# A change to a kernel

A Trainium2 kernel in raw Bass. Each change is traced through the code before it is run; then its result is given, and at the end why.

## The inputs

From the reference program:

~~~python
D_MODEL = 1024
BATCH = 1
SEQ = 512
DEPTH = 2
CTX_LEN = 256
GRID_W = 64
D_MIX = D_MODEL
W_ATTN = D_MIX // 4
W_FOURIER = D_MIX // 4
W_CONV = D_MIX // 4
W_POOL = D_MIX // 4
HEAD_DIM = 64
N_Q_HEADS = W_ATTN // HEAD_DIM
N_KV_HEADS = 2
Q_PER_KV = N_Q_HEADS // N_KV_HEADS
N_FOURIER_HEADS = 4
FOURIER_HEAD_DIM = W_FOURIER // N_FOURIER_HEADS
CONV_WIDTH = 31
POOL_WINDOWS = (2, 4, 8, 16)
POOL_GROUP = W_POOL // len(POOL_WINDOWS)
D_FF = -(-(8 * D_MODEL) // (3 * 256)) * 256
ROPE_THETA = 10000.0
Q_BLOCK = 128
EPS = 1e-6
ATTN_SCALE = HEAD_DIM ** -0.5
OFF_Q = 0
OFF_K = OFF_Q + N_Q_HEADS * HEAD_DIM
OFF_V = OFF_K + N_KV_HEADS * HEAD_DIM
OFF_F = OFF_V + N_KV_HEADS * HEAD_DIM
OFF_C = OFF_F + W_FOURIER
OFF_P = OFF_C + 2 * W_CONV
D_IN = OFF_P + W_POOL
RET_HEADS = 8
RET_DK = 64
RET_DV = 128
RET_CHUNK = 128
CONV_W = 1024
CONV_K = 3
MLA_HEADS = 8
MLA_NOPE = 128
MLA_ROPE = 64
MLA_DV = 128
Q_LORA = 384
KV_LORA = 256
ATTN_BLOCK = 128
ROPE_BASE = 10000.0
def setup_inputs(seed=0):
    out = dict(first_inputs(seed))
    for name, value in second_inputs(seed + 1).items():
        if name != "x":
            out[name + "_2"] = value
    return out
def setup_inputs(seed=0):
    import zlib
    import numpy as np
    out = dict(_drawn_inputs(seed))
    spreads = {}
    factors = {'g_norm1': 3.294,
     'q_norm_g': 8.0,
     'k_norm_g': 8.0,
     'conv_dw_b': 4.54,
     'conv_ln_g': 6.771,
     'conv_ln_b': 6.039,
     'pool_scale': 5.072,
     'post_norm_2': 3.716,
     'even_conv_b_2': 30.727,
     'ret_gn_2': 6.412,
     'q_a_norm_2': 8.0,
     'kv_a_norm_2': 4.925}
    for name, (base, spread) in spreads.items():
        noise = np.random.default_rng([zlib.crc32(name.encode()), seed]).standard_normal(out[name].shape)
        drawn = base * np.exp(spread * noise) if base else spread * noise
        out[name] = __import__('jax').numpy.asarray(drawn.astype(out[name].dtype))
    for name, factor in factors.items():
        out[name] = (out[name] * factor).astype(out[name].dtype)
    return out
~~~

## The kernel

This version passes the check below. Parts that the changes do not touch are left out, as marked.

~~~python
from contextlib import ExitStack
import numpy as np
import concourse.bass as bass
from concourse import mybir
F32 = mybir.dt.float32
F32R = mybir.dt.float32r
BF16 = mybir.dt.bfloat16
I32 = mybir.dt.int32
ALU = mybir.AluOpType
ACT = mybir.ActivationFunctionType
AX = mybir.AxisListType
P = 128
NX, NC = 512, 256
NT = NX + NC
DC = 8
FH = 11
EPS = 1e-6
RING = 4
# ... lines 19 to 31 left out
        self.name, self.kc, self.n, self.j0, self.at = name, kc, n, j0, at
# ... lines 33 to 48 left out
GEMM = {g.name: g for g in GEMMS}
def bank_table():
    bank, rank, b, used = [], [], 1, [0, 0]
    for g in GEMMS:
        for p in range(g.n):
            if (g.name[:3], p) in (("win", 0), ("win", 12), ("wou", 0)):
                b = int(p == 0 and g.name[:3] == "win")
            used[b] += 1
            bank.append(b)
            rank.append(used[b])
# ... lines 59 to 77 stand in the diff
ORDER = ring_order()
def mods_done(k):
    return 2 * (k + 1 - MOD_PE)
PAR = {}
def _par_layout():
    at = 0
# ... lines 84 to 93 left out
        at += w
    return at
NPAR = _par_layout()
CON = {}
# ... lines 98 to 104 stand in the diff
NCON = _con_layout()
def wait(eng, sem, value):
    if value > 0:
        eng.wait_ge(sem, value)
# ... lines 109 to 143 left out
def mix_order(l):
    order, ends = [], pair_ends(l)
# ... lines 146 to 165 left out
OPS, _at = {}, 0
for _name, _n in (("win0", 8), ("mix0", mix_ops(0)), ("fin00", 8), ("win1", 8), ("mix1", mix_ops(1)),
                  ("fin10", 8), ("eqk", 8), ("eg", 8), ("econv", 8), ("oin", 8), ("latent", 5), ("attn", 8), ("end", 0)):
    OPS[_name] = _at
    _at += _n
def build_program(nc, d):
    stack = ExitStack()
    with stack:
        base = nc.sbuf_base
        top = [(base + 63) // 64 * 64]
        def at(name, shape, dt, offset):
            return nc.alloc_sbuf_tensor_at(name, [P, shape], dt, offset=offset)
        def sb(name, width, dt=F32):
            t = at(name, width, dt, top[0])
            top[0] += (width * 4 + 63) // 64 * 64
            return t
        X = sb("resid", DC * NT)[:, :].rearrange("p (c t) -> p c t", c=DC)
        scratch_hi = top[0]
        XH = sb("operand_hi", DC * NT, F32R)[:, :].rearrange("p (c t) -> p c t", c=DC)
        scratch_lo = top[0]
        XL = sb("operand_lo", DC * NT, F32R)[:, :].rearrange("p (c t) -> p c t", c=DC)
        ring = [sb(f"ring{s}", FH * P) for s in range(RING)]
        whi = [sb(f"whi{s}", FH * P, F32R) for s in range(2)]
        wlo = [sb(f"wlo{s}", FH * P, F32R) for s in range(2)]
        par = sb("par", NPAR)
        con = sb("con", NCON)
        cosT, sinT = sb("cosT", NX), sb("sinT", NX)
# ... lines 193 to 199 stand in the diff
        def pa(name):
            a, w = PAR[name]
            return par[:, a:a + w]
        def co(name):
            a, w = CON[name]
            return con[:, a:a + w]
# ... lines 206 to 210 left out
        PR = projf[:, :].rearrange("p (c t) -> p c t", c=6)
# ... lines 212 to 221 left out
        wf = smallw[:, 0:512].rearrange("p (k m) -> p k m", k=2)
        wpw = smallw[:, 512:1024].rearrange("p (k m) -> p k m", k=2)
        wpl = smallw[:, 1024:1280].rearrange("p (k m) -> p k m", k=2)
        zone = top[0] = max(top[0], region + 24 * NX * 4)
# ... lines 226 to 231 stand in the diff
            at(f"dft{4 + s}", 512, F32, scratch_hi + 2 * NT * 4 + 2048 * s) for s in range(2)]
        LN = (glu[:, 0, :], glu[:, 1, :], W[6], W[6])
        modw = [at("modw0", DC * P, F32, region), at("modw1", DC * P, F32, region + 7 * NT * 4),
                at("modw2", DC * P, F32, pool_at), at("modw3", DC * P, F32, zone + 6 * NT * 4), at("modw4", DC * P, F32, rope_tables)]
# ... lines 236 to 242 left out
        QK = sb("ret_qk", 8 * NX)[:, :].rearrange("p (c t) -> p c t", c=8)
        VE = sb("ret_v", 4 * 1024)[:, :].rearrange("p (b f) -> p b f", b=4)
# ... lines 245 to 278 left out
        def ps(name, width):
            return stack.enter_context(nc.psum_tensor(name, [P, width], F32))
        F, S = ps("prod0", 1024), ps("prod1", 2048)
        G = [F, S[:, 0:1024]]
        M0, M1, MM = S[:, 1024:2048], ps("misc1", 512), ps("misc2", 512)
        def sem(name):
            return stack.enter_context(nc.semaphore(name))
        ring_landed = [sem(f"ring_landed{s}") for s in range(RING)]
# ... lines 287 to 297 stand in the diff
        t_ready, operand, operand_lo, odd_lo = sem("t_ready"), sem("operand"), sem("operand_lo"), sem("odd_lo")
        resid_ready = sem("resid_ready")
        conv_tick, dve_step, act_step = sem("conv_tick"), sem("dve_step"), sem("act_step")
        ft_ready, ft_copied, dft_landed, dft_used, fy_copied = (
            sem("ft_ready"), sem("ft_copied"), [sem(f"dft_landed{s}") for s in range(6)], sem("dft_used"), sem("fy_copied"))
        pair_scores, pair_negmax, pair_exp, pair_probs, pair_turned, pair_copied, pair_weighed = (
            sem("pair_scores"), sem("pair_negmax"), sem("pair_exp"), sem("pair_probs"), sem("pair_turned"), sem("pair_copied"),
            sem("pair_weighed"))
        mp_ready, rb_ready, turned, turn_copied = sem("mp_ready"), sem("rb_ready"), sem("turned"), sem("turn_copied")
        qk_normed, rot_ready, rope_done = sem("qk_normed"), sem("rot_ready"), sem("rope_done")
        scores_ready, negmax_ready, exp_done = sem("scores_ready"), sem("negmax_ready"), sem("exp_done")
# ... lines 309 to 315 left out
        def landed(eng, what):
            r = PLACE[what]
            eng.wait_ge(ring_landed[r % RING], 16 * (r // RING + 1))
# ... lines 319 to 322 left out
        def win_width(l, p):
            return NT if l == 0 or p in (6, 7, 8) else NX
        def score_bank(i, ahead):
            return G[i % 2] if ahead == 1 else G[i % 2][:, NX * (i // 2 % 2):NX * (i // 2 % 2) + NX]
        def ret_bank(step, a):
            return (M0[:, 512:1024], MM[:, 0:512])[a] if step == 1 else (F[:, 512:1024], S[:, 512:1024])[a]
# ... lines 329 to 337 stand in the diff
                kind, i = ORDER[r - RING]
# ... lines 339 to 345 stand in the diff
                r = PLACE["mod", k]
                slot(r)
                sp.dma_start(ring[r % RING][:, 0:DC * P], d["wmod"][k]).then_inc(ring_landed[r % RING], 16)
            def load_panel(j):
                r, g = PLACE["panel", j], next(g for g in GEMMS if j < g.j0 + g.n)
                slot(r)
                sp.dma_start(ring[r % RING][:, 0:g.kc * P], d[f"w{g.kc}"][g.at + j - g.j0]).then_inc(ring_landed[r % RING], 16)
            def load_own_mod(k):
                own = (k - MOD_RING) % 4 if k < MOD_WOUT else 4
                if k > MOD_WOUT:
                    sp.wait_ge(mod_step, mods_done(k - 1))
                elif k == MOD_WOUT:
                    sp.wait_ge(rope_done, 4)
# ... lines 359 to 373 stand in the diff
                        for tb in range(6 - 2 * l):
                            sp.dma_start(dft[tb][:, :], d["dftx"][tb] if tb < 4 else d["dftc"][tb - 4]).then_inc(dft_landed[tb], 16)
                if j == GEMM["wout0"].j0 + 3:
                    sp.wait_ge(operand_lo, OPS["mix0"] + mix_order(0)["pool", 1, 0] + 1)
# ... lines 378 to 385 left out
                    load_own_mod(own)
            for c in range(DC):
                sp.wait_ge(resid_ready, DC + c + 1)
                sp.dma_start(d["out"][:, c, :], X[:, c, 0:NX]).then_inc(out_landed, 16)
# ... lines 390 to 399 stand in the diff
                    pool.wait_ge(operand, OPS[name] + c + 1)
                    nc.gpsimd.tensor_tensor(XL[:, c, 0:width], W[4 + c % 4][:, 0:width], XH[:, c, 0:width].bitcast(F32),
                                            ALU.subtract).then_inc(odd_lo, 1)
            for g in GEMMS:
# ... lines 404 to 412 left out
                    nc.gpsimd.tensor_tensor(wlo[j % 2][:, 0:w], ring[PLACE["panel", j] % RING][:, 0:w],
                                            whi[j % 2][:, 0:w].bitcast(F32), ALU.subtract).then_inc(lo_ready, 1)
        @block.tensor
        def _(pe):
            n = dict(sq=0, inst=0, rope=0, unit=0, turn=0, added=0, direct=0, spread=0, fy=0)
            def panel(name, p, high, low, width, first, stop, order=range(FH), ready=None):
                g = GEMM[name]
                j = g.j0 + p
                b, v = BANK[j], j % 2
                if first == 0:
                    pe.wait_ge(lo_ready, j + 1)
                    wait(pe, bank_free[b], RANK[j] - 1)
                for i in range(first, stop):
                    k = order[i]
                    if ready is not None:
                        ready(k)
                    for q, (w, a) in enumerate(((whi, high(k)), (whi, low(k)), (wlo, high(k)))):
                        for t0, tn in [s for s in SEGS if s[0] < width]:
                            mm = pe.matmul(G[b][:, t0:t0 + tn], w[v][:, k * P:(k + 1) * P], a[:, t0:t0 + tn],
                                           start=(i == 0 and q == 0), stop=(i == g.kc - 1 and q == 2))
                if stop == g.kc:
                    mm.then_inc(panel_done, 1)
            def big(name, high, low, width, ready=0, after=None, hidden=0, begin=0, panels=None):
                g = GEMM[name]
                def first_ready(k):
                    if name in MODULATED and k % 2:
                        pe.wait_ge(odd_lo, DC // 2 * MODULATED.index(name) + k // 2 + 1)
                    elif hidden:
                        pe.wait_ge(h_lo, hidden - FH + k + 1)
                    else:
                        wait(pe, operand_lo, ready + k + 1)
                for p in range(begin, g.n if panels is None else panels):
                    panel(name, p, high, low, width(p) if callable(width) else width, 0, g.kc, ready=None if p else first_ready)
                    if after is not None:
                        after(p)
            xh, xl = (lambda k: XH[:, k, :]), (lambda k: XL[:, k, :])
            def sum_squares(nchunks, width, sq_tiles, by_head=False, total=None, out=None, gap=0):
                out = MM if out is None else out
                h, nb = (2, width // P) if by_head else (1, width // P)
                sel = co("half") if by_head else ones[:, 0:1]
                wait(pe, sd_ready, n["inst"])
                if total is not None:
                    n["added"] += DC - 1
                    pe.wait_ge(square_added, n["added"])
                for c in range(nchunks):
                    if total is None:
                        n["direct"] += 1
                        pe.wait_ge(sq_ready, n["direct"])
                    square = sq_tiles[n["sq"] % 2] if total is None else total
                    for tb in range(nb):
                        t = tb * P + (gap if tb > 3 else 0)
                        mm = pe.matmul(out[:, h * tb:h * tb + h], square[:, t:t + P], sel,
                                       start=(c == 0 and tb == 0), stop=(c == nchunks - 1 and tb == nb - 1),
                                       skip_group_check=True)
                    mm.then_inc(sq_used, 1)
                    n["sq"] += 1
                n["inst"] += 1
            def spread_roots(width, sq_tiles, free=None):
                pe.wait_ge(rs_ready, n["spread"] + 1)
                if free is not None:
                    free()
                r = sq_tiles[2 + n["spread"] % 2]
                for tb in range(width // P):
                    mm = pe.transpose(M0[:, tb * P:(tb + 1) * P], r[:, tb * P:(tb + 1) * P], ident)
                mm.then_inc(rb_ready, 1)
                n["spread"] += 1
            def rms(nchunks, width, sq_tiles, by_head=False, free=None, total=None):
                sum_squares(nchunks, width, sq_tiles, by_head, total)
                spread_roots(width, sq_tiles, free)
# ... lines 482 to 530 left out
            def mixers(l):
# ... lines 532 to 619 left out
                def scores(i):
                    h, q0, nq, k0, nk = pairs[i]
                    wait(pe, pair_exp, 2 * (before + i))
                    for qb in range(nq):
                        for c0 in range(0, nk, NX):
                            cn = min(NX, nk - c0)
                            for a in range(2):
                                rows, o = slice(64 * a, 64 * a + 64), 1024 * a + nk * qb + c0
                                mm = pe.matmul(S[:, o:o + cn], PR[rows, 2 + h // 2, q0 + P * qb:q0 + P * qb + P],
                                               PR[rows, 4 + h // 2, k0 + c0:k0 + c0 + cn], start=True, stop=True)
                    mm.then_inc(pair_scores, 1)
                def turn_probs(i, c):
                    at = chunk_base(l, i) + c
                    qb, first = pieces(pairs[i])[c]
# ... lines 634 to 636 left out
                    for q in range(4):
                        t = qb * pairs[i][4] + (first + q // 2) * P
                        mm = pe.transpose(M1[:, q * P:(q + 1) * P], W[2 * (i % 2) + q % 2][:, t:t + P], ident)
                    mm.then_inc(pair_turned, 1)
                def weigh(i, c):
                    h, q0, nq, k0, nk = pairs[i]
                    at = chunk_base(l, i) + c
                    qb, first = pieces(pairs[i])[c]
# ... lines 645 to 647 left out
                    for q in range(4):
                        kb, a, t = k0 // P + first + q // 2, q % 2, q0 % NX + P * qb
                        mm = pe.matmul(MM[64 * a:64 * a + 64, t:t + P],
# ... lines 651 to 654 left out
                def wout(p, first, stop):
                    def ready(k):
                        if k in (0, 1):
                            pe.wait_ge(operand_lo, ops + mix_ops(l) - (0 if k else 2 - l))
# ... lines 659 to 674 left out
                            weigh(i, c - 1)
                        between(i, c)
                    weigh(i, c)
                pe.wait_ge(pair_exp, 2 * (before + len(pairs)))
# ... lines 679 to 697 stand in the diff
                        sum_squares(1, win_width(l, p - 1), W, True)
                    if 2 <= p - 4 <= 5:
                        spread_roots(win_width(l, p - 2), W, lambda: wait(pe, qk_normed, 4 * l + p - 6))
                    if 2 <= p - 5 <= 5:
                        pe.wait_ge(qk_normed, 4 * l + p - 6)
                        rotate(PR[:, p - 5, 0:NX], co("perm1"))
# ... lines 704 to 710 stand in the diff
                for half in range(2):
                    big(f"fin{l}{half}", xh, xl, width, ready=OPS[f"fin{l}0"])
                    big(f"fout{l}{half}", lambda k: HH[:, k, :], lambda k: HL[:, k, :], width, hidden=FH * (2 * l + half + 1))
            rms(1, NX, W, total=fh)
            def turn_value(name, j, half=None):
                freed(pe, j)
                turn((vfD if name == "ov" else vfE)[j % 2], NX // P, lambda: wait(pe, turn_copied, n["turn"] - (half is None)), half)
# ... lines 718 to 721 left out
            def ret_scores_step(pair, step):
# ... lines 723 to 727 left out
                for jb, c0, cn in RET_STEPS[step]:
                    o = c0 - RET_STEPS[step][0][1]
                    for a in range(2):
                        part = slice(64 * a, 64 * a + 64)
                        mm = pe.matmul(ret_bank(step, a)[:, o:o + cn], QK[part, 4 + pair, jb * P:(jb + 1) * P],
                                       QK[part, pair, jb * P:NX], start=True, stop=True)
                mm.then_inc(ret_scores, 1)
            def ret_weigh(h):
# ... lines 736 to 741 left out
                for q, (jb, c0, cn) in enumerate(steps):
                    mm = pe.matmul(M1[:, jb * P:NX], VE[:, jb, h * P:(h + 1) * P], scT[h % 2][:, c0:c0 + cn],
# ... lines 744 to 795 left out
            big("ov", lambda k: LKH[:, k, :], lambda k: LKL[:, k, :], NX,
                after=lambda p: turn_value("ov", GEMM["ov"].j0 + p - 1) if p else None)
# ... lines 798 to 800 left out
            def score2(unit, o):
                h, q0, _, nk = unit
                part = slice(64 * (h % 2), 64 * (h % 2) + 64)
# ... lines 804 to 811 left out
        def _(act):
            n = dict(sq=0, added=0, inst=0, mp=0, t=0, unit=0, turn=0, fy=0)
            eps = co("eps")
# ... lines 815 to 833 left out
            def rms(sources, width, Wt, ready):
                for c, src in enumerate(sources):
                    ready(c)
                    wait(act, sq_used, n["sq"] - 1)
                    nc.scalar.activation(Wt[n["sq"] % 2][:, 0:width], src, ACT.Square).then_inc(sq_ready, 1)
                    n["sq"] += 1
            def square(c, src, width, tile, total, ready):
                ready(c)
                if c > 1:
                    act.wait_ge(square_added, n["added"])
                nc.scalar.activation((total if c == 0 else tile)[:, 0:width], src, ACT.Square).then_inc(square_ready, 1)
                n["added"] += c > 0
                n["sq"] += c == DC - 1
            def root(width, dim, heads=1, source=None):
                source = MM if source is None else source
                act.wait_ge(sq_used, n["sq"])
                wait(act, rs_ready, n["inst"] - 1)
                k, a = heads * width // P, 12 * (n["inst"] % 2)
# ... lines 852 to 862 stand in the diff
                    for dst in (XH[:, c, :], W[4 + c % 4][:, :])[:1 + c % 2]:
                        for s, (t0, tn) in enumerate([s for s in SEGS if s[0] < width]):
                            m = 2 * ((24 if which else 0) + c) + s
# ... lines 866 to 871 stand in the diff
                    n["t"] += 1
                    nc.scalar.activation(dst[:, c, 0:NX], Wt[6 + c % 2][:, 0:NX], ACT.Copy).then_inc(operand, 1)
            def mix_out(src, dst, scale=None):
                act.wait_ge(mp_ready, n["mp"] + 1)
                n["mp"] += 1
                if scale is None:
                    nc.scalar.activation(dst, src, ACT.Copy).then_inc(operand, 1)
                else:
                    nc.scalar.activation(dst, src, ACT.Copy, scale=scale).then_inc(operand, 1)
# ... lines 881 to 909 left out
            def mixers(l, win_out):
                width, segs = tok(l)
                pairs, ends, nb, fb, before = pairs1(l), pair_ends(l), width // P, 6 * l, 10 * l
                wide = ACC_W if l == 0 else NX
                def between(i, c):
                    for step in BETWEEN[l].get((i, c), []):
                        kind = step[0]
# ... lines 917 to 955 left out
                def end(i):
                    if i in ends:
                        h, q0, qn = ends[i]
                        act.wait_ge(pair_weighed, chunk_base(l, i + 1))
                        nc.scalar.activation(XH[:, h // 2, q0:q0 + qn], MM[:, 0:qn], ACT.Copy).then_inc(operand, 1)
                exps(0)
                for i in range(len(pairs)):
                    between(i, "a")
                    end(i - 1)
                    for c in range(len(pieces(pairs[i]))):
                        at = chunk_base(l, i) + c
                        act.wait_ge(pair_turned, at + 1)
                        wait(act, pair_weighed, at - 2)
                        nc.scalar.activation(probs_t[at % 3][:, :], M1[:, :], ACT.Copy).then_inc(pair_copied, 1)
                        between(i, c)
# ... lines 971 to 986 stand in the diff
                act.dma_start(smallw[:, :], d["small"][l]).then_inc(small_landed, 16)
                def win_out(p, src, free, l=l, segs=segs):
                    tw = win_width(l, p)
# ... lines 990 to 996 left out
                    elif p != 8:
                        ins = nc.scalar.activation(PR[:, (p - 2) if p < 8 else (p - 9), 0:tw], src[:, 0:tw], ACT.Copy)
                    else:
# ... lines 1000 to 1005 stand in the diff
                        tw = win_width(l, p)
                        rms([PR[:, p - 2, 0:tw]], tw, W, lambda _: freed(act, GEMM[f"win{l}"].j0 + p))
                    if p == 10:
                        n["turn"] += 1
                        act.wait_ge(turned, n["turn"])
                        nc.scalar.activation(vtok[:, 0:NT], M0[:, 0:NT], ACT.Copy).then_inc(turn_copied, 1)
# ... lines 1012 to 1046 left out
            def by_token(dst, p, half=None):
                act.wait_ge(turned, n["turn"] + 1)
                half = 512 * (n["turn"] % 2) if half is None else half
# ... lines 1050 to 1146 left out
        def _(dve):
            n = dict(inst=0, step=0, rope=0, unit=0, squared=0, added=0, spread=0, op=0, conv=0, tap=0)
            def link(ins):
                n["step"] += 1
                ins.then_inc(dve_step, 1)
                dve.wait_ge(dve_step, n["step"])
# ... lines 1153 to 1175 left out
                nc.vector.tensor_tensor(wlo[j % 2][:, 0:w], ring[PLACE["panel", j] % RING][:, 0:w], whi[j % 2][:, 0:w].bitcast(F32),
                                        ALU.subtract).then_inc(lo_ready, 1)
# ... lines 1178 to 1180 left out
            def low_operand(dst, src, hi, scale=None):
                dve.wait_ge(operand, n["op"] + 1)
                if scale is None:
                    ins = nc.vector.tensor_tensor(dst, src, hi.bitcast(F32), ALU.subtract)
                else:
# ... lines 1186 to 1192 stand in the diff
                ws = [s for s in SEGS if s[0] < width]
                def low(c):
                    dve.wait_ge(operand, ops + c + 1)
                    for s, (t0, tn) in enumerate(ws):
                        m = 2 * ((24 if which else 0) + c) + s
                        ins = nc.vector.scalar_tensor_tensor(XL[:, c, t0:t0 + tn], W[4 + c % 4][:, t0:t0 + tn],
                                                             pa(f"mod{l}")[:, m:m + 1],
# ... lines 1200 to 1205 stand in the diff
                        dve.wait_ge(operand_lo, ops + c - 2)
                    for s, (t0, tn) in enumerate(ws):
                        a = 16 * which + 8 * s + c
                        ins = nc.vector.scalar_tensor_tensor(W[4 + c % 4][:, t0:t0 + tn], X[:, c, t0:t0 + tn], afac[:, a:a + 1],
                                                             r[:, t0:t0 + tn], ALU.mult, ALU.mult)
                    ins.then_inc(t_ready, 1)
                    if c % 2:
                        low(c - 1)
                n["op"] += DC
# ... lines 1215 to 1237 left out
            def modulate(k, w):
                wait(dve, mod_step, mods_done(k - 1))
                for s in range(2):
                    col = par[:, PAR["mod0"][0] + 2 * k + s:PAR["mod0"][0] + 2 * k + s + 1]
                    nc.vector.tensor_tensor_reduce((junk, w)[s][:, 0:DC * P], w[:, 0:DC * P], silu_c[:, 1024 * s:1024 * (s + 1)],
                                                   1.0, col, ALU.mult, ALU.add, col).then_inc(mod_step, 1)
            def ring_mod(k):
                landed(dve, ("mod", k))
                modulate(k, ring[PLACE["mod", k] % RING])
# ... lines 1247 to 1250 left out
            def modulation(l, which):
                m3 = pa(f"mod{l}").rearrange("p (m s) -> p m s", s=2)
                for s in range(2):
                    ins = nc.vector.scalar_tensor_tensor(afac[:, 16 * which + 8 * s:16 * which + 8 * s + 8],
                                                         m3[:, 8 + 24 * which:16 + 24 * which, s], 1.0,
                                                         pa(("g1", "g2")[which] + str(l)), ALU.add, ALU.mult)
                link(ins)
# ... lines 1258 to 1278 left out
                    link(nc.vector.tensor_scalar(ang, ang, co("inv"), None, ALU.mult))
# ... lines 1280 to 1319 left out
            def mixers(l, beside, behind):
# ... lines 1321 to 1323 left out
                def between(i, c):
                    for step in BETWEEN[l].get((i, c), []):
                        kind = step[0]
# ... lines 1327 to 1368 left out
                for i in range(len(pairs)):
# ... lines 1370 to 1372 left out
                    between(i, "a")
                    end(i - 1)
                    beside(i)
                    for c in range(3):
# ... lines 1377 to 1398 stand in the diff
                        nc.vector.memset(glu[:, c, a:b_], 0.0)
                    for a, b_ in ((0, POOLPAD), (PP_AT[0] + NX, PP_AT[1]), (PP_AT[1] + NC, PP_W)):
                        ins = nc.vector.memset(pp[:, c, a:b_], 0.0)
                    if l == 1:
# ... lines 1403 to 1415 stand in the diff
                    if tap == 0:
                        ins = nc.vector.tensor_scalar(o, glu[:, c, 0:wide], w, par[:, dwba + c:dwba + c + 1], ALU.mult, ALU.add)
                    else:
                        dve.wait_ge(conv_tick, ticks[c])
                        ins = nc.vector.scalar_tensor_tensor(o, glu[:, c, tap:tap + wide], w, o, ALU.mult, ALU.add)
# ... lines 1421 to 1423 left out
                def conv_taps(stop, alone=(13, 10)[l]):
                    while n["tap"] < stop:
                        t = n["tap"] - alone
                        if t < 0:
                            conv_tap(0, n["tap"])
                        elif t < 2 * (CONV - alone):
                            conv_tap(t % 2, alone * (1 - t % 2) + t // 2)
                        else:
                            conv_tap(1, n["tap"] - CONV)
                        n["tap"] += 1
                n["tap"] = 0
                for c in range(2):
# ... lines 1436 to 1438 left out
                    for s, (t0, tn) in enumerate(segs):
                        ins = nc.vector.tensor_tensor(glu[:, c, GLU_AT[s]:GLU_AT[s] + tn], G[b][:, t0:t0 + tn],
                                                      acc[:, c, t0:t0 + tn], ALU.mult)
# ... lines 1442 to 1453 stand in the diff
                        c, tw = p - 4, win_width(l, p - 2)
                        r = inverted(tw)
                        nc.vector.scalar_tensor_tensor(PR[:, c, 0:tw], PR[:, c, 0:tw], pa(f"qg{l}" if c < 4 else f"kg{l}"), r,
# ... lines 1457 to 1463 stand in the diff
                    e = PP_W
                    if part == 0:
                        link(nc.vector.tensor_tensor(pA[:, 1:e], u[:, 0:e - 1], u[:, 1:e], ALU.add))
# ... lines 1467 to 1476 left out
                    for s, (t0, tn) in enumerate(segs):
                        a = PP_AT[s]
                        for side, q in enumerate((a, a + tn - 8)):
                            tab = co("edge")[:, 16 * c + 8 * side:16 * c + 8 * side + 8]
                            ins = nc.vector.tensor_tensor(pB[:, q:q + 8], pB[:, q:q + 8], tab, ALU.mult)
                    link(ins)
                    for s, (t0, tn) in enumerate(segs):
                        a = PP_AT[s]
                        ins = nc.vector.scalar_tensor_tensor(pp[:, c, a:a + tn], pB[:, a:a + tn], co("invw")[:, c:c + 1],
# ... lines 1486 to 1496 stand in the diff
                def beside_wout(p, g=GEMM[f"wout{l}"]):
                    for k in ((1, 2), (3, 4), (5, 6), (7,), (8,), (9,), (10, 11), ())[p]:
                        own_mod(MOD_RING + k)
# ... lines 1500 to 1504 left out
                if l == 0:
                    dve.wait_ge(mod_step, mods_done(39))
# ... lines 1507 to 1646 left out
def panel(w, cols):
    w = np.asarray(w)[:, cols]
    return w.reshape(-1, P, P).transpose(1, 0, 2).reshape(P, -1)
# ... lines 1650 to 1663 left out
        for half in range(2):
# ... lines 1665 to 1687 left out
def parameters(inp):
    par = np.zeros((P, NPAR), np.float32)
    def put(name, v):
        a, w = PAR[name]
        par[:, a:a + w] = v
# ... lines 1693 to 1711 left out
def constants():
    con = np.zeros((P, NCON), np.float64)
    def put(name, v):
        a, w = CON[name]
        con[:, a:a + w] = v
# ... lines 1717 to 1726 left out
    win = np.array([2, 4, 8, 16])[np.stack([i // 64, 2 + i // 64], axis=1)]
    put("invw", 1.0 / win)
    edge = np.ones((P, 2, 2, 8))
    for c in range(2):
        for q in range(8):
            w = win[:, c]
            edge[:, c, 0, q] = w / np.minimum(w, q + w // 2)
            edge[:, c, 1, q] = w / np.minimum(w, 8 - q + w // 2)
# ... lines 1735 to 1740 stand in the diff
    out = []
    for nn in (NX, NC):
        a = 2 * np.pi * (np.outer(np.arange(nn), np.arange(nn)) % nn) / nn
        s = 1.0 / np.sqrt(nn * 64.0)
# ... lines 1745 to 1752 left out
def rope_tables():
    inv = 10000.0 ** (-np.arange(16) / 16.0)
# ... lines 1755 to 1761 left out
def kernel(**inputs):
# ... lines 1763 to 1769 left out
    for l in range(2):
        small[l, :, 0:512] = inp["w_fourier"][l].reshape(2, P, 256).transpose(1, 0, 2).reshape(P, 512)
        small[l, :, 512:1024] = inp["w_conv_pw"][l].reshape(2, P, 256).transpose(1, 0, 2).reshape(P, 512)
        for q in range(4):
            part, at = 64 * (q % 2), 1024 + P * (q // 2) + 64 * (q % 2)
# ... lines 1775 to 1794 left out
~~~

## The check

Each version is built for the chip and then run in the instruction-level simulator with its race detector on. The run must end, and the outputs must be finite and agree with the reference within bounds. A version can fail by a data race, a semaphore race, a deadlock, NaN or inf, wrong values, a read of memory that it has not written, or a refusal by the build. The simulator fills memory that was never written with NaN and refuses most reads of bytes that still belong to an earlier tile.

## Change 1, to the kernel above

~~~diff
--- before.py
+++ after.py
@@ -59,19 +59,18 @@
             b = 1 - b
     return bank, rank
 BANK, RANK = bank_table()
-MOD_PE = 8
-MOD_FIRST = 16
+MOD_PE = 16
 MOD_RING = 28
 MOD_WOUT = 40
 MOD_ALL = 96
 def ring_order():
     panels = [("panel", j) for g in GEMMS for j in range(g.j0, g.j0 + g.n)]
-    first = [("mod", k // 2 + MOD_PE * (1 - k % 2)) for k in range(MOD_FIRST)]
-    order = first + panels[:2]
-    for i in range(4):
-        order += [("mod", MOD_FIRST + k) for k in ((0, 1), (2,), (3,), (4,))[i]] + [panels[2 + i]]
+    first = [("mod", k // 2 + DC * (1 - k % 2)) for k in range(MOD_PE)]
+    order = first[:6] + panels[:2] + first[6:] + panels[2:4]
+    for i in range(5):
+        order += [("mod", MOD_PE + i), panels[4 + i]]
     cut = GEMM["wout0"].j0 + 2
-    return order + panels[6:cut] + [("mod", k) for k in range(MOD_FIRST + 5, MOD_RING)] + panels[cut:]
+    return order + panels[9:cut] + [("mod", k) for k in range(MOD_PE + 5, MOD_RING)] + panels[cut:]
 NPANEL = sum(g.n for g in GEMMS)
 KC_OF = [g.kc for g in GEMMS for _ in range(g.n)]
 PLACE = {what: r for r, what in enumerate(ring_order())}
@@ -98,7 +97,7 @@
 def _con_layout():
     at = 0
     for name, w in (("ident", 128), ("ones", 128), ("perm1", 128), ("perm2", 128), ("mask", 128),
-                    ("invw", 2), ("edge", 32), ("inv", 1), ("eps", 1), ("half", 2)):
+                    ("invw", 2), ("edge", 32), ("inv", 1), ("eps", 1), ("half", 2), ("pick", 2)):
         CON[name] = (at, w)
         at += w
     return at
@@ -193,7 +192,6 @@
         rope_tables = top[0] - 2 * NX * 4
         afac = sb("afac", 32)
         stat = sb("stat", 32)
-        silu_cp = sb("silu_c_by_feature", 16)
         rootT = sb("rootT", 24)
         region = top[0]
         silu_c = at("silu_c", 2 * DC * P, F32, SBUF_END - 8 * DC * P)
@@ -226,6 +224,8 @@
         W = [sb(f"work{s}", NT) for s in range(8)]
         endA = top[0]
         probs_t = [at(f"probs_t{s}", 512, F32, zone + 4 * NT * 4 + 2048 * s) for s in range(3)]
+        silu_cp = at("silu_c_by_feature", 32 * DC, F32, region)
+        mod_rows = [at(f"mod_rows{s}", 2 * P, F32, region + 1024 * (s + 1)) for s in range(2)]
         pB, pA = at("pool_b", PP_W, F32, scratch_hi), at("pool_a", PP_W, F32, scratch_lo)
         ftok = at("fourier_tok", 6 * 512, F32, scratch_hi + 4 * NT * 4)
         dft = [at(f"dft{s}", 1024, F32, scratch_lo + 2 * NT * 4 + 4096 * s) for s in range(4)] + [
@@ -287,11 +287,13 @@
         panel_done = sem("panel_done")
         bank_free = [sem("bank_free0"), sem("bank_free1")]
         mod_step, shift_used, c_ready, c_landed = sem("mod_step"), sem("shift_used"), sem("c_ready"), sem("c_landed")
-        shift_read = sem("shift_read")
+        pad_cleared, pad_ready = sem("pad_cleared"), sem("pad_ready")
+        mod_copied, mod_picked, mod_read = sem("mod_copied"), sem("mod_picked"), sem("mod_read")
         modw_landed = [sem(f"modw_landed{s}") for s in range(5)]
         hi_ready, lo_ready = sem("hi_ready"), sem("lo_ready")
         h_hi, h_lo, gated = sem("h_hi"), sem("h_lo"), sem("gated")
-        par_landed, x_landed, small_landed = sem("par_landed"), sem("x_landed"), sem("small_landed")
+        par_landed, x_landed, small_landed = sem("par_landed"), [sem(f"x_landed{s}") for s in range(4)], sem("small_landed")
+        con_landed = sem("con_landed")
         rope_landed, out_landed = sem("rope_landed"), sem("out_landed")
         sq_ready, sq_used, sd_ready, rs_ready = sem("sq_ready"), sem("sq_used"), sem("sd_ready"), sem("rs_ready")
         square_ready, square_added = sem("square_ready"), sem("square_added")
@@ -329,9 +331,9 @@
         block = stack.enter_context(nc.Block())
         @block.sync
         def _(sp):
-            sp.dma_start(silu_c[:, :], d["c"]).then_inc(c_landed, 16)
             sp.dma_start(par[:, :], d["par"]).then_inc(par_landed, 16)
-            sp.dma_start(con[:, :], d["con"]).then_inc(par_landed, 16)
+            for s in range(4):
+                sp.dma_start(X[:, 2 * s:2 * s + 2, :], d["xt"][:, 2 * s:2 * s + 2, :]).then_inc(x_landed[s], 16)
             def slot(r):
                 if r < RING:
                     return
@@ -339,7 +341,7 @@
                 if kind == "panel":
                     sp.wait_ge(lo_ready, i + 1)
                 elif i < MOD_PE:
-                    sp.wait_ge(shift_used, i + 1)
+                    sp.wait_ge(shift_used, 2 * (i % DC) + 2 - i // DC)
                 else:
                     sp.wait_ge(mod_step, mods_done(i))
             def load_mod(k):
@@ -359,15 +361,14 @@
                 elif k >= MOD_RING + 4:
                     sp.wait_ge(mod_step, mods_done(k - 4))
                 sp.dma_start(modw[own][:, :], d["wmod"][k]).then_inc(modw_landed[own], 16)
-            for r in range(RING // 2):
-                load_mod(ORDER[r][1])
-            sp.dma_start(X[:, :, :], d["xt"]).then_inc(x_landed, 16)
             own = MOD_RING
-            for kind, j in ORDER[RING // 2:]:
+            for kind, j in ORDER:
                 if kind == "mod":
                     load_mod(j)
                     continue
                 load_panel(j)
+                if j == 3:
+                    sp.dma_start(silu_c[:, :], d["c"]).then_inc(c_landed, 16)
                 for l in range(2):
                     if j == GEMM[f"wout{l}"].j0 + 1:
                         sp.wait_ge(panel_done, last(f"win{l}") + 1)
@@ -390,10 +391,6 @@
             sp.wait_ge(out_landed, 16 * DC)
         @block.gpsimd
         def _(pool):
-            for c in range(1, DC):
-                pool.wait_ge(square_ready, c + 1)
-                wait(pool, square_added, c - 1)
-                nc.gpsimd.tensor_tensor(W[1][:, :], W[1][:, :], W[0][:, :], ALU.add).then_inc(square_added, 1)
             def odd_lows(name):
                 width = NX if name == "fin10" else NT
                 for c in range(1, DC, 2):
@@ -679,19 +676,51 @@
                 wout(1, 0, 3)
                 wout(0, 7, 8)
                 wout(1, 3, 8)
-            pe.wait_ge(c_ready, 1)
-            for k in range(MOD_PE):
-                landed(pe, ("mod", k))
-                w = ring[PLACE["mod", k] % RING]
-                for c in range(DC):
-                    mm = pe.matmul(M0[:, 2 * k:2 * k + 2], w[:, c * P:(c + 1) * P], silu_cp[:, 2 * c:2 * c + 2],
-                                   start=(c == 0), stop=(c == DC - 1))
-                mm.then_inc(shift_used, 1)
+            def modulate(c):
+                bank = (M1, MM)[c % 2]
+                wait(pe, mod_read, c - 1)
+                for q in (1, 0):
+                    landed(pe, ("mod", DC * q + c))
+                    w = ring[PLACE["mod", DC * q + c] % RING]
+                    for i in range(DC):
+                        g = 32 * (i % 4)
+                        mm = pe.matmul(bank[g:g + 32, P * q:P * q + P], silu_cp[:, 32 * i:32 * i + 32], w[:, i * P:(i + 1) * P],
+                                       start=(i < 4), stop=(i >= 4))
+                    mm.then_inc(shift_used, 1)
+            def pick(c):
+                pe.wait_ge(mod_copied, c + 1)
+                for q in range(2):
+                    mm = pe.matmul((M1, MM)[c % 2][:, 256 + 2 * q:258 + 2 * q], mod_rows[c % 2][:, P * q:P * q + P], co("pick"),
+                                   start=True, stop=True)
+                mm.then_inc(mod_picked, 1)
+            def first_panels(p, k):
+                def ready(k):
+                    if k % 2:
+                        pe.wait_ge(odd_lo, k // 2 + 1)
+                    else:
+                        pe.wait_ge(operand_lo, k + 1)
+                panel("win0", p, xh, xl, NT, k, k + 1, ready=ready)
+            pe.wait_ge(con_landed, 16)
+            sum_squares(DC, NT, W, out=F[:, 0:8])
+            pe.wait_ge(pad_ready, 1)
+            modulate(0)
+            modulate(1)
+            pick(0)
+            spread_roots(NT, W)
+            modulate(2)
+            pick(1)
+            for k in range(DC + 2):
+                if k < DC:
+                    first_panels(0, k)
+                if k > 1:
+                    first_panels(1, k - 2)
+                if k + 3 < DC:
+                    modulate(k + 3)
+                if k + 2 < DC:
+                    pick(k + 2)
             for l in range(2):
                 width, segs = tok(l)
-                if l == 0:
-                    rms(1, NT, W, free=lambda: pe.wait_ge(shift_read, 1), total=W[1])
-                else:
+                if l == 1:
                     rms(1, NT, W, total=fh)
                 def qk_norm(p, l=l):
                     if 2 <= p - 3 <= 5:
@@ -704,7 +733,8 @@
                     if p == 10:
                         freed(pe, GEMM[f"win{l}"].j0 + 8)
                         turn(W[5], NT // P, lambda: None)
-                big(f"win{l}", xh, xl, lambda p, l=l: win_width(l, p), ready=OPS[f"win{l}"], after=qk_norm, panels=12)
+                big(f"win{l}", xh, xl, lambda p, l=l: win_width(l, p), ready=OPS[f"win{l}"], after=qk_norm, panels=12,
+                    begin=0 if l else 2)
                 mixers(l)
                 big(f"wout{l}", xh, xl, width, begin=2)
                 rms(1, width, W, total=W[1])
@@ -852,11 +882,19 @@
                 nc.scalar.activation(rootT[:, a:a + k], source[:, 0:k], ACT.Sqrt, bias=eps,
                                      scale=1.0 / dim).then_inc(sd_ready, 1)
                 n["inst"] += 1
+            def mod_copy(c):
+                act.wait_ge(shift_used, 2 * c + 2)
+                wait(act, mod_picked, c - 1)
+                nc.scalar.activation(mod_rows[c % 2][:, :], (M1, MM)[c % 2][:, 0:256], ACT.Copy).then_inc(mod_copied, 1)
             def norm_mod(l, which, width):
-                root(width, 1024)
-                if l == 0 and which == 0:
+                first = l == 0 and which == 0
+                root(width, 1024, source=F[:, 0:8] if first else None)
+                if first:
+                    mod_copy(0)
                     high(0)
+                    mod_copy(1)
                     high(1)
+                    mod_copy(2)
                 for c in range(DC):
                     act.wait_ge(t_ready, n["t"] + 1)
                     n["t"] += 1
@@ -866,6 +904,8 @@
                             ins = nc.scalar.activation(dst[:, t0:t0 + tn], W[4 + c % 4][:, t0:t0 + tn], ACT.Identity,
                                                        bias=pa(f"mod{l}")[:, m:m + 1])
                     ins.then_inc(operand, 1)
+                    if first and c + 3 < DC:
+                        mod_copy(c + 3)
             def normed_high(dst, k, Wt):
                 for c in range(k):
                     act.wait_ge(t_ready, n["t"] + 1)
@@ -971,16 +1011,15 @@
                     if i + 1 < len(pairs):
                         exps(i + 1)
                 end(len(pairs) - 1)
-            act.wait_ge(par_landed, 32)
-            nc.scalar.activation(silu_cp[:, :], pa("c"), ACT.Silu)
-            act.wait_ge(c_landed, 16)
-            nc.scalar.activation(silu_c[:, :], silu_c[:, :], ACT.Silu).then_inc(c_ready, 1)
-            act.wait_ge(x_landed, 16)
+            act.dma_start(con[:, :], d["con"]).then_inc(con_landed, 16)
+            act.wait_ge(par_landed, 16)
+            act.wait_ge(pad_cleared, 1)
+            nc.scalar.activation(silu_cp[:, :].rearrange("p (c s) -> p c s", c=DC)[:, :, 0:2],
+                                 pa("c").rearrange("p (c s) -> p c s", c=DC), ACT.Silu).then_inc(pad_ready, 1)
+            rms([X[:, c, 0:NT] for c in range(DC)], NT, W, lambda c: act.wait_ge(x_landed[c // 2], 16))
+            act.wait_ge(con_landed, 16)
             for l in range(2):
                 width, segs = tok(l)
-                if l == 0:
-                    for c in range(DC):
-                        square(c, X[:, c, 0:NT], NT, W[0], W[1], lambda c: None)
                 norm_mod(l, 0, NT)
                 act.dma_start(cosT[:, :], d["cosx"]).then_inc(rope_landed, 16)
                 act.dma_start(sinT[:, :], d["sinx"]).then_inc(rope_landed, 16)
@@ -1000,6 +1039,9 @@
                         ins = nc.scalar.activation(W[5][:, 0:tw], src[:, 0:tw], ACT.Copy)
                     ins.then_inc(free, 1)
                 def qk_norm(p, l=l):
+                    if l == 0 and p == 1:
+                        act.wait_ge(c_landed, 16)
+                        nc.scalar.activation(silu_c[:, :], silu_c[:, :], ACT.Silu).then_inc(c_ready, 1)
                     if 5 <= p <= 8:
                         root(win_width(l, p - 1), 64, 2)
                     if 4 <= p <= 7:
@@ -1186,7 +1228,14 @@
                     ins = nc.vector.scalar_tensor_tensor(dst, src, scale, hi.bitcast(F32), ALU.mult, ALU.subtract)
                 ins.then_inc(operand_lo, 1)
                 n["op"] += 1
-            def norm_mod(l, which, width):
+            def mod_chunk(c):
+                both = pa("mod0")[:, 0:4 * DC].rearrange("p (b c s) -> p c b s", b=2, c=DC)[:, c]
+                dve.wait_ge(mod_picked, c + 1)
+                nc.vector.tensor_tensor(both, both, (M1, MM)[c % 2][:, 256:260].rearrange("p (b s) -> p b s", b=2),
+                                        ALU.add).then_inc(mod_read, 1)
+                dve.wait_ge(mod_read, c + 1)
+                link(nc.vector.tensor_scalar(afac[:, c:c + DC + 1:DC], both[:, 1], 1.0, pa("g10")[:, c:c + 1], ALU.add, ALU.mult))
+            def norm_mod(l, which, width, before=None):
                 r = invert(width, W)
                 name = ("win", "fin")[which] + str(l) + "0" * which
                 ops, odds = OPS[name], DC // 2 * MODULATED.index(name)
@@ -1200,6 +1249,8 @@
                                                              XH[:, c, t0:t0 + tn].bitcast(F32), ALU.add, ALU.subtract)
                     ins.then_inc(operand_lo, 2)
                 for c in range(DC):
+                    if before is not None:
+                        before(c)
                     if c >= 4 and c % 2:
                         dve.wait_ge(odd_lo, odds + (c - 4) // 2 + 1)
                     elif c >= 4:
@@ -1377,22 +1428,13 @@
                         between(i, c)
                     behind(i)
                 end(len(pairs) - 1)
-            dve.wait_ge(par_landed, 32)
-            dve.wait_ge(c_ready, 1)
-            for k in range(MOD_PE, MOD_FIRST):
-                ring_mod(k)
-            dve.wait_ge(shift_used, MOD_PE)
-            shift = pa("mod0")[:, 0:2 * MOD_PE]
-            nc.vector.tensor_tensor(shift, shift, M0[:, 0:2 * MOD_PE], ALU.add).then_inc(shift_read, 1)
-            dve.wait_ge(shift_read, 1)
-            dve.wait_ge(mod_step, mods_done(MOD_FIRST - 1))
-            n["squared"] += DC
-            n["added"] += DC - 1
-            modulation(0, 0)
-            dve.wait_ge(x_landed, 16)
+            nc.vector.memset(silu_cp[:, :], 0.0).then_inc(pad_cleared, 1)
+            dve.wait_ge(par_landed, 16)
+            for s in range(4):
+                dve.wait_ge(x_landed[s], 16)
             for l in range(2):
                 width, segs = tok(l)
-                norm_mod(l, 0, NT)
+                norm_mod(l, 0, NT, mod_chunk if l == 0 else None)
                 g = GEMM[f"win{l}"]
                 for c in range(2):
                     for a, b_ in ((0, HALO), (GLU_AT[0] + NX, GLU_AT[1]), (GLU_AT[1] + NC, GLU_W)):
@@ -1403,13 +1445,7 @@
                         nc.vector.memset(glu[:, c, GLU_AT[1]:GLU_AT[1] + NC], 0.0)
                         ins = nc.vector.memset(pp[:, c, PP_AT[1]:PP_AT[1] + NC], 0.0)
                 link(ins)
-                if l == 0:
-                    for k in range(MOD_FIRST, MOD_FIRST + 3):
-                        ring_mod(k)
                 panel_low(g.j0 + 2)
-                if l == 0:
-                    for k in range(MOD_FIRST + 3, MOD_FIRST + 5):
-                        ring_mod(k)
                 dwa, dwba, ticks = PAR[f"dw{l}"][0], PAR[f"dwb{l}"][0], {}
                 def conv_tap(c, tap, wide=ACC_W if l == 0 else NX, dwa=dwa, dwba=dwba, ticks=ticks):
                     w, o = par[:, tap + dwa + c * CONV:tap + dwa + c * CONV + 1], acc[:, c, 0:wide]
@@ -1442,12 +1478,20 @@
                     ins.then_inc(bank_free[b], 1)
                     freed(dve, j)
                     panel_low(g.j0 + 3 + 2 * c)
-                    conv_taps(((7, 20), (5, 12))[l][c])
+                    if l == 0 and c == 0:
+                        dve.wait_ge(c_ready, 1)
+                    if l == 0:
+                        ring_mod(MOD_PE + 2 * c)
+                    conv_taps(((5, 16), (5, 12))[l][c])
                     panel_low(g.j0 + 4 + 2 * c)
-                    conv_taps(((13, 26), (10, 18))[l][c])
+                    if l == 0:
+                        ring_mod(MOD_PE + 2 * c + 1)
+                    conv_taps(((9, 21), (10, 18))[l][c])
                 dve.wait_ge(rope_landed, 32 * (l + 1))
                 for p in range(5, 11):
                     panel_low(g.j0 + p + 2)
+                    if l == 0 and p == 5:
+                        ring_mod(MOD_PE + 4)
                     if 2 <= p - 3 <= 5:
                         invert_roots(win_width(l, p - 1), W, 2)
                     if 2 <= p - 4 <= 5:
@@ -1457,7 +1501,7 @@
                                                        ALU.mult, ALU.mult).then_inc(qk_normed, 1)
                     if 2 <= p - 5 <= 5:
                         rope(PR[:, p - 5, 0:NX], W[4][:, 0:NX])
-                    conv_taps(((33, 39, 45, 51, 57, 62), (25, 35, 45, 53, 57, 62))[l][p - 5])
+                    conv_taps(((25, 30, 35, 40, 45, 50), (25, 35, 45, 53, 57, 62))[l][p - 5])
                 def pooling(c, part, g=g, segs=segs):
                     freed(dve, g.j0 + 11 + c)
                     u, hi_part, lo_part = pp[:, c, :], slice(64, P), slice(0, 64)
@@ -1486,11 +1530,14 @@
                                                              pp[:, c, a:a + tn], ALU.mult, ALU.subtract)
                     ins.then_inc(pool_ready, 1)
                 def beside(i, l=l):
-                    for c, part in (((0, 0),), ((0, 1), (1, 0)), ((1, 1),))[i] if i < 3 else ():
+                    if l == 0 and i < 3:
+                        conv_taps(54 + 4 * i)
+                    i -= 3 * (1 - l)
+                    for c, part in (((0, 0),), ((0, 1), (1, 0)), ((1, 1),))[i] if 0 <= i < 3 else ():
                         pooling(c, part)
                 def behind(i, l=l):
                     if l == 0 and i in (0, 3, 4, 5, 6, 7, 8):
-                        ring_mod(MOD_FIRST + 5 + (0, 3, 4, 5, 6, 7, 8).index(i))
+                        ring_mod(MOD_PE + 5 + (0, 3, 4, 5, 6, 7, 8).index(i))
                 mixers(l, beside, behind)
                 if l == 0:
                     dve.wait_ge(mod_step, mods_done(MOD_RING - 1))
@@ -1735,6 +1782,7 @@
     put("edge", edge.reshape(P, 32))
     put("inv", (10000.0 ** (-(np.arange(0, 64, 2, dtype=np.float32)) / np.float32(64)))[i % 32][:, None])
     put("eps", EPS)
+    put("pick", i[:, None] % 32 == np.arange(2)[None, :])
     put("half", i[:, None] // 64 == np.arange(2)[None, :])
     return con.astype(np.float32)
 def dft_tables():
~~~

### Trace

1. Hunks in order.
   - The ring order puts mods 8,0,9,1,10,2 first, then panels 0 and 1, with MOD_PE=16.
   - `con` gains "pick". silu_cp moves to `region` (1024 B) and mod_rows sit at region+1024 and +2048.
   - Semaphores: pad_*, mod_copied/picked/read, con_landed and four x_landed are new; shift_read goes.
   - SP loads X in four parts and silu_c after panel 3. Pool's squares loop goes.
   - PE gains modulate/pick on M1/MM, sums of squares in F, and win0 panels 0 and 1 interleaved.
   - ACT gains mod_copy, rms squares and a later Silu. DVE gains mod_chunk.
   - ring_mod 16 to 20 move among the conv taps. Taps 50 to 62 move to `beside` pairs 0 to 2, and layer 0 pooling moves to pairs 3 to 5.

2. Ring counts. `slot` for mod i<16 waits `2 * (i % DC) + 2 - i // DC`. PE runs q=1 then q=0, so mod 8 gives 1, mod 0 gives 2, mod 10 gives 5 and mod 7 gives 16, matching shift_used. Place 10 (mod 12) reuses panel 0's slot and waits lo_ready 1. Place 11 (mod 4) waits lo_ready 2. Place 24 (mod 18) waits mods_done(16)=2, place 26 waits 4, place 28 waits 6. DVE runs mods 16, 17, 18, 19, 20 in that order, each before the load that waits on it.

3. Does the PE, ACT, DVE, Pool chain close on itself?
   - Start: modulate(0), modulate(1), pick(0) (mod_copied 1), spread_roots, then modulate(2) on mod_read 1. DVE reaches mod_chunk(0) after the roots, and pick(0) precedes them.
   - k=0: operand_lo 1 needs low(0) at DVE c=1, hence mod_picked 2, and pick(1) is already issued. ACT's c=0 follows mod_copy(2), shift_used 6, done.
   - k=3: odd_lo 2 needs operand 4. ACT c=3 follows mod_copy(5), shift_used 12, issued by PE at k=2.
   - k=6: low(6) needs mod_picked 8, issued at k=5.
   - Pool's order of panel lows 0 and 1 against odd_lows("win0") is in left-out lines; the printed waits form no cycle by themselves.

4. Modulate arithmetic. The output is [32,128] at partitions 0, 32, 64, 96. i<4 starts and i>=4 adds. The Trainium skill's PSUM page says start clears bits over a bank times the written quadrants, not data, so the finished q=1 columns survive q=0's start. Rows 0 and 1 of each quadrant hold the two sides. `i % 32 == 0/1` sums the four quadrants, giving [feature, side]. silu_cp's other 30 columns are zeroed (pad_cleared) before ACT writes two. Every byte read is written.

5. Bank use. ACT reads bank c%2 before pick(c) (mod_copied). DVE reads it after mod_picked, and modulate(c+2) waits mod_read c+1. The other parity is another bank. mod_rows reuse waits mod_picked c-1, which for c=2 means pick(0) is complete. F[:,0:8] is read by ACT's root before rs_ready, which PE awaits before any panel. M0 holds the roots and is untouched.

6. DVE mod_chunk. `both[:, b]` is columns 16b+2c+s, and picked columns 256+2q+s match. afac c and c+8 match `16*which+8*s+c`. mod_read and link order the same-engine reads. ACT's bias read follows t_ready. One PSUM operand is legal.

7. Squares accounting. ACT and PE both reach sq=8, and sq_used reaches 8. square_added loses seven increments, with Pool's loop, PE's total path and DVE's counts removed alike. con is awaited by PE and ACT; DVE gets it through sd_ready. c_ready comes from ACT at p=1, whose call sits in left-out lines, before DVE's ring_mod(16).

8. silu_cp is last read by modulate(7) and mod_rows by pick(7), before panel 0 ends.

9. Pooling moved: where is its scratch? `pB, pA = at("pool_b", PP_W, F32, scratch_hi), at("pool_a", PP_W, F32, scratch_lo)`. scratch_hi is the start of XH and scratch_lo the start of XL, so pB covers XH chunk 0 and pA covers XL chunk 0, each PP_W wide (over 768 columns). Does anything live arrive there by pairs 3 to 5? `end(i)` on ACT writes `XH[:, h // 2, q0:q0 + qn]`, chunk 0 for the first heads. The DVE `end` presumably writes the low half into XL chunk 0; its body is left out.

10. When is the first end? Layer 0 has 10 pairs (`before = 10 * l`). A score tile is NT=768 wide, so x queries against 768 keys take one block per pair: four x pairs per head pair, plus one context pair. MM accumulates `q0 % NX + P*qb`, so one head pair's x blocks stay together. `wout` waits for all but the last `2 - l` operands for k=0, so chunk 0's attention finishes before chunk 1's last two pieces. In the passing code pooling ran at pairs 0 to 2, each after end(i-1), so no chunk 0 end could precede it. This gives the first end at pair 3, XH[:,0,0:512].

11. Run by hand with `i -= 3 * (1 - l)`. DVE i=3: end(2) is empty, pooling(0,0) fills pA/pB. ACT i=4: `end(i - 1)` copies MM into XH[:,0,0:512], over pB. DVE i=4: end(3) forms the low part, then beside(4) runs pooling(0,1), reading and writing pB, and pooling(1,0), whose `pA[:, 1:e]` overwrites XL chunk 0. At i=5 pooling(1,1) writes again. No later end rewrites columns 0:512 of chunk 0. wout0 then multiplies pooling scratch as attention output. Pool channels are also computed from overwritten sums.

12. Is that a race first? DVE's end(3) should await `operand`, which orders the i=4 accesses after ACT's write. For pooling(0,0) at i=3 against ACT's end(3), ACT passes exps(4) first, which needs DVE's maximum for pair 4; its place relative to beside(3) is left out. A race is possible there, wrong content is not schedule-dependent. BETWEEN[0]'s pool steps are left out too, so a wait on pool_ready at an early pair could instead hang.

13. Weighing: the new modulation chain closes on its semaphores. The delayed pooling reuses XH/XL chunk 0 after attention's first result is stored there. The forecast is finite wrong values, with an unordered write at pair 3 as the next candidate and a hang over pool_ready behind it. The remaining doubt is the unseen pair order.

Verdict before the run: it gives wrong values (chance of passing: 27 in 100).

### Result

The version failed with a data race.

~~~text
RaceCondition: Single-core race (core 0)
WRITE(operand_hi_50) without proper synchronization with prior op WRITE(pool_b_88) which is DVE instruction #218, but this WRITE is only synchronized with DVE instructions through #216.
Prior Instruction I-15850 : DVE TensorTensor wait:S[dve_step]>=41 out=[dt.float32@pool_b_88_set+51202:[[800, 64], [1, 796]]] in=[dt.float32@pool_a_89_set+51201:[[800, 64], [1, 796]], dt.float32@pool_a_89_set+51203:[[800, 64], [1, 796]]] op=AluOpType.add 
Current Instruction I-13400 : ACT Activation wait:S[pair_weighed]>=12 out=[dt.float32r@operand_hi_50_set:[[6144, 128], [1, 512]]] in=[dt.float32@misc2_set:[[512, 128], [1, 512]], 0, 1, 0] func=ActivationFunctionType.Copy  update:S[operand]++1
~~~

## Trying a fix

Steps 9 to 12 found it: `pool_b_88` is pB on `operand_hi_50` chunk 0, and ACT's `pair_weighed` >= 12 belongs to end(3), unordered against a pooling write. Pooling must again finish in pairs 0 to 2; no printed place shows spare scratch. The shift of `i` goes; the taps stay.

~~~diff
--- before.py
+++ after.py
@@ -1533,5 +1533,4 @@
                     if l == 0 and i < 3:
                         conv_taps(54 + 4 * i)
-                    i -= 3 * (1 - l)
                     for c, part in (((0, 0),), ((0, 1), (1, 0)), ((1, 1),))[i] if 0 <= i < 3 else ():
                         pooling(c, part)
~~~

Layer 0 pooling returns to the pairs where the passing kernel ran it, before the first attention copy into chunk 0, so pA and pB are dead by then. The deferred taps precede it in the same calls and add no wait on pooling. What remains open is whether a left-out convolution step in `BETWEEN[0]` expects all 62 taps before pair 2, or whether a later part of the change hides another fault. The first risk is moderate, since the run already reached end(3). Chance of passing: 73 in 100.

The patched version passed the check.

The run confirms that undoing the shift removes the race and that the deferred taps and new modulation chain pass with it, in the simulator and not on a chip. The patch cures the fault and gives up the delay of layer 0's pooling. The cause's "must again finish in pairs 0 to 2" is too strong: separate scratch, or a wait before `end(3)` after pooling moved to end by pair 3, would also do.

## Why change 1 failed

The rule, from the message, is that two engines' writes to the same bytes need an ordering wait; the Trainium skill's overview also calls unsynchronised access a real hazard. Before the change, pooling was issued by pair 2, and likely the maximum that `exps(4)` awaits ordered it ahead of ACT's `end(3)`. A chip would be harmed: even if the race resolved well, pooling at pair 4 would overwrite the stored operand.

The trace in hindsight. Step 12 described this very pair, `pooling(0,0)` against ACT's `end(3)`, but called the race only "possible" because "ACT passes exps(4) first", and step 13 put wrong values above it. Any wait inside `exps(4)` covers only DVE instructions issued before the maximum it awaits, and that place is left out. The printed `end` has one wait, `act.wait_ge(pair_weighed, chunk_base(l, i + 1))`, and that counts PE work. PE's own waits on DVE could have carried an order, but the message shows that ACT was ordered only through DVE instruction #216, two before the write of pB. The reuse in step 11 was real, but its overwrite comes at pair 4, whereas the unordered write is met at `end(3)` itself, before any output is compared.

Step 10's count of four pairs before the first end holds, as do the ring counts in step 2 and the modulation chain in step 3. The patched version lacks the overwrite of step 11 as well, because its pooling is issued by pair 2.

To carry over. When work that uses scratch laid over an operand buffer is moved later, find the first store into that buffer and the wait on the storing engine that covers the scratch's last access. If that wait counts only a third engine's progress, look also at what that engine had waited for. If neither that chain nor an earlier wait can be shown to cover the access, put the race ahead of the wrong values that the same overlap would give.
